# Two-layer transformer with attention and pooling branches and a mixture of experts

A Trainium2 kernel in raw Bass, and a series of changes to it. Each change is traced through the code, then its result is given.

Each engine runs its own instruction stream, and semaphores alone order them. The sync engine streams weight blocks into the two slots of `ring_w`; the scalar engine writes each chunk's high part to `w_hi` and the vector engine the remainder to `w_lo`. The tensor engine walks `PLAN` over four PSUM banks in rotation, where `bank_ready` announces a result and `bank_free` its evacuation. The expert phase then takes two experts at a time: one-hot matmuls gather the ranked tokens of two such pairs into `xe_t`, the up and down products follow, and `combine` adds the outputs into `acc`. `count_i` tells the engines of the expert phase through `more_rounds` how many further rounds the fullest expert needs.

## The inputs

The reference program's inputs, by name, type and shape:

~~~text
x: float32 [1, 256, 1024]
w_in: float32 [2, 1024, 6656]
rel_bias: float32 [2, 8, 513]
pool_w: float32 [2, 4, 128, 128]
pool_scale: float32 [2, 512]
lambda_q1: float32 [2, 64]
lambda_k1: float32 [2, 64]
lambda_q2: float32 [2, 64]
lambda_k2: float32 [2, 64]
subln_g: float32 [2, 128]
w_branch_a: float32 [2, 512, 1024]
w_branch_b: float32 [2, 512, 1024]
w_branch_c: float32 [2, 512, 1024]
w_out: float32 [2, 1024, 1024]
ln1_g: float32 [2, 1024]
ln1_b: float32 [2, 1024]
router_w: float32 [2, 1024, 64]
router_bias: float32 [2, 64]
expert_w_gate_up: float32 [2, 64, 1024, 512]
expert_w_down: float32 [2, 64, 256, 1024]
shared_w_gate_up: float32 [2, 1024, 512]
shared_w_down: float32 [2, 256, 1024]
ln2_g: float32 [2, 1024]
ln2_b: float32 [2, 1024]
~~~

## The kernel

This version passes the check below. Parts that the changes do not touch are left out, as marked.

~~~python
from contextlib import ExitStack
import concourse.bass as bass
from concourse import mybir
F32 = mybir.dt.float32
F32R = mybir.dt.float32r
BF16 = mybir.dt.bfloat16
I32 = mybir.dt.int32
ALU = mybir.AluOpType
ACT = mybir.ActivationFunctionType
AX = mybir.AxisListType.X
P = 128
D = 1024
KD = D // P
S = 256
TT = S // P
L = 2
CHUNK = 64
WIDTH = 512
KW = WIDTH // P
NE = 64
PAIRS = NE // 2
FE = 256
KF = FE // P
SLOTS = 64
USED = 56
ROUNDS = -(-S // USED)
GROUPS = 8
TOPK_GROUPS = 4
ROUTED_SCALE = 2.5
ALPHA = (2 * L) ** 0.25
LN_EPS = 1e-5
RMS_EPS = 1e-5
REL_CLIP = 256
NEG = -1e30
POOL_WINDOWS = (2, 4, 8, 16)
ROPE_THETA = 500000.0
ROPE_DIM = 16
CONST = {}
CONST_COLS = 0
for _name, _width in (("ident", P), ("cos", S), ("sin", S), ("rotate", P), ("mask", S), ("iota", SLOTS),
                      ("earlier", GROUPS * GROUPS), ("ones", P), ("ramp", 4 * 16), ("rounds", ROUNDS - 1), ("before", P)):
    CONST[_name] = (CONST_COLS, CONST_COLS + _width)
    CONST_COLS += _width
Z_BLOCKS = [("qa", 0), ("ka", 512), ("va", 1024), ("qc", 2048), ("kc", 2560), ("vc", 3072), ("ub", 1536),
            ("ga", 3584), ("ga", 4096), ("gb", 4608), ("gb", 5120), ("gc", 5632), ("gc", 6144)]
BLOCKS = ([("z", b) for b in range(9)] + [("branch", 0)] + [("z", 9), ("z", 10), ("branch", 1)]
          + [("z", 11), ("z", 12), ("branch", 2), ("out", 0), ("out", 1), ("shared_up", 0), ("shared_down", 0)])
NB = len(BLOCKS)
WBUFS = 3
UNITS = 8
def unit(i):
    return i // 4, (i % 4) // 2, i % 2
def plan():
    sc = lambda i: [("scores", i, 0), ("scores", i, 1)]
# ... lines 55 to 69 left out
PLAN = plan()
NT = len(PLAN)
INDEX = {task: n for n, task in enumerate(PLAN)}
RING = 4
CHUNKS = []
# ... lines 75 to 77 left out
NC = len(CHUNKS)
CHUNK_AT = {c: n for n, c in enumerate(CHUNKS)}
LAST_TASK = [("z", 2 * b + h, 0) if kind == "z" else ("branch", b, 2 * h + 1) for kind, b, h in CHUNKS]
AFTER_TASK = {task: n + WBUFS for n, task in enumerate(LAST_TASK) if n + WBUFS < NC}
def low_tasks():
    at = {}
    for task, n in AFTER_TASK.items():
        first = INDEX[task]
        last = first
        while last + 1 < NT and PLAN[last + 1][0] not in ("z", "branch"):
            last += 1
        inside = [PLAN[k] for k in range(first, last + 1) if PLAN[k][0] == "scores" and PLAN[k][2] == 1]
        at[inside[0] if inside else PLAN[last]] = n
    return at
LOW_AT = low_tasks()
assert len(LOW_AT) == len(AFTER_TASK)
BLOCK_OF_Z = {b: n for n, (kind, b) in enumerate(BLOCKS) if kind == "z"}
BLOCK_OF = {(kind, b): n for n, (kind, b) in enumerate(BLOCKS) if kind != "z"}
def build(nc, x, w_in, rel_bias, pool_w, pool_scale, lambda_q1, lambda_k1, lambda_q2, lambda_k2, subln_g,
# ... lines 97 to 99 left out
    with ExitStack() as ctx:
        def sb(name, shape, dt=F32):
            return ctx.enter_context(nc.sbuf_tensor(name, shape, dt))
        def sem(name):
            return ctx.enter_context(nc.semaphore(name))
# ... lines 105 to 125 left out
        rstd = sb("rstd", [P, TT])
        sel_b = sb("sel_b", [P, TT, NE], BF16)
        group_s = sb("group_s", [P, TT, GROUPS])
        group_r = sb("group_r", [P, TT, GROUPS])
        wsum = sb("wsum", [P, TT])
        count_f = sb("count_f", [P, 1])
        over = sb("over", [P, ROUNDS - 1])
        count_i = sb("count_i", [P, L], I32)
        slot_of = sb("slot_of", [P, TT, ROUNDS * NE])
        gate_f = sb("gate_f", [P, TT, NE])
        gate_parts = sb("gate_parts", [P, TT, NE, 2], F32R)
        turn_pick = sb("turn_pick", [P, TT, P + 8], F32R)
        onehot = sb("onehot", [P, TT, 2 * P], F32R)
        onehot_t = sb("onehot_t", [P, S], F32R)
        hid = sb("hid", [P, FE])
        hid_t = sb("hid_t", [P, KF, P])
        def region(name, size):
            first = (nc.sbuf_base + 31) // 32 * 32
            sb(name, [P, size // 4])
            return lambda n, offset, shape, dt=F32: nc.alloc_sbuf_tensor_at(n, shape, dt, offset=first + offset)
        KB = 1024
# ... lines 147 to 166 left out
        arena = sb("arena", [P, 20480])
        def view(at, *shape, dt=F32):
            size = 1
            for n in shape:
                size *= n
            words = size if dt == F32 else size // 2
            v = arena[:, at:at + words]
            if dt != F32:
                v = v.bitcast(dt)
            if len(shape) == 2:
                v = v.rearrange("p (a b) -> p a b", a=shape[0])
            elif len(shape) == 3:
                v = v.rearrange("p (a b c) -> p a b c", a=shape[0], b=shape[1])
            return v
        gu_b = view(0, 2, KD, 2 * FE)
        dn_b = view(8192, 2, KF, D)
        xg_hi, xg_lo = [nc.alloc_sbuf_tensor_at(name, [P, TT, KD, P], F32R, offset=arena_at + 4 * at)
                        for name, at in (("xg_hi", 12288), ("xg_lo", 14336))]
        xe_t = view(16384, KD, 4 * USED)
        y_hi = nc.alloc_sbuf_tensor_at("y_hi", [P, D], F32R, offset=arena_at + 4 * 18432)
        y_lo = nc.alloc_sbuf_tensor_at("y_lo", [P, D], F32R, offset=arena_at + 4 * 19456)
        gu = [gu_a[:], gu_b, ring_w[:].rearrange("p e (k n) -> p e k n", k=KD)]
        dn = [dn_a[:], dn_b, dn_c[:]]
        qa_t, ka_t, va = view(0, KW, S), view(1024, KW, S), view(2048, TT, WIDTH)
        qc_t, kc_t, vc = view(3072, KW, S), view(4096, KW, S), view(5120, TT, WIDTH)
        ub_t = view(6144, KW, S)
        probs = [view(7168, 4, S), view(8192, 4, S)]
        probs_t = view(9216, 4, 2, P)
        yc_t, mixed, pooled = view(11264, KW, S), view(12288, KW, S), view(13312, KW, S)
        bias_rev = view(14336, 8, S)
        yb_t = view(2048, KW, S)
        sig = view(0, KD, S)
        merged = view(18432, KD, S)
# ... lines 200 to 206 left out
        banks = [ctx.enter_context(nc.psum_tensor(f"bank{n}", [P, 512], F32)) for n in range(8)]
        acc = [[banks[2 * t + h] for h in range(2)] for t in range(TT)]
        bank_shared = acc[0]
        bank_gather, bank_even, bank_odd, bank_t = banks[4:8]
        def const(name):
            a, b = CONST[name]
            return cst[:, a:b]
# ... lines 214 to 278 left out
        def at(l, task):
            n = l * NT + INDEX[task]
            return n, n % RING, n // RING
        def bank(l, task):
            return banks[4 + at(l, task)[1]]
        def wait_task(eng, l, task):
            eng.wait_ge(bank_ready, at(l, task)[0] + 1)
        def wait_evac(eng, l, task):
            _, b, uses = at(l, task)
            eng.wait_ge(bank_free[b], uses + 1)
        def free(ins, l, task):
            ins.then_inc(bank_free[at(l, task)[1]], 1)
        def more_rounds(eng, l):
            eng.wait_ge(count_ready, l + 1)
            more = eng.value_load(count_i[0:1, l:l + 1], min_val=0, max_val=ROUNDS - 1)
            return eng.snap(more).with_bounds(min_val=0, max_val=ROUNDS - 1)
        def x_tile(t, j):
            return t[:, 4 * (j % 2):4 * (j % 2) + 4, P * (j // 2):P * (j // 2) + P]
        def chunk_in(n):
            kind, b, h = CHUNKS[n]
            if kind == "z":
                return ring_w[:, BLOCK_OF_Z[b] % 2, :].rearrange("p (k n) -> p k n", k=KD)[:, :, S * h:S * h + S]
            return ring_w[:, BLOCK_OF[kind, b] % 2, :].rearrange("p (k n) -> p k n", k=KW)[:, :, WIDTH * h:WIDTH * h + WIDTH]
        def chunk_part(buffers, n):
            part = buffers[n % WBUFS][:]
            return part if CHUNKS[n][0] == "z" else part.rearrange("p (k a) n -> p k (a n)", k=KW)
        HALVES = PAIRS // 2
        SIX, LONG = 6, 4
        SHORT_FROM = 2 + SIX * LONG
        IN_LONG = SHORT_FROM // 3 + 1
        assert SHORT_FROM % 3 == 2 and SHORT_FROM % 2 == 0 and SHORT_FROM < PAIRS
        def short_steps(more):
            return more * HALVES + (HALVES - SHORT_FROM // 2)
        def loads_before(l, shorts, slot):
            return l * (IN_LONG - 1) if slot == 2 else l * IN_LONG + shorts
        def norm_std(act, l, which, t):
            act.wait_ge(var_ready, TT * (2 * l + which) + t + 1)
            nc.scalar.activation(std[:, t:t + 1], mean_var[:, t, 1:2], ACT.Sqrt,
                                 bias=eps[:, 0:1]).then_inc(std_ready, 1)
        def load_ln(eng, l, which):
            g, b = ((ln1_g, ln1_b), (ln2_g, ln2_b))[which]
            eng.dma_start(ln_gb[:, 0, :], g[l].partition_broadcast(P)).then_inc(ln_in, 16)
            eng.dma_start(ln_gb[:, 1, :], b[l].partition_broadcast(P)).then_inc(ln_in, 16)
        def load_bias(eng, l):
            head = 2 * REL_CLIP + 1
            rows = bass.AP(tensor=rel_bias.tensor, offset=rel_bias.offset + l * 8 * head + REL_CLIP - P + 1,
                           ap=[[1, P], [head, 8], [1, S]])
            eng.dma_start(bias_rev, rows).then_inc(bias_in, 16)
        def load_params(eng, l):
            eng.dma_start(router_sb[:], router_w[l].rearrange("(p k) e -> p k e", k=KD)).then_inc(params_in, 16)
            eng.dma_start(pool_w_sb[:], pool_w[l].rearrange("g c d -> c g d")).then_inc(params_in, 16)
        block = ctx.enter_context(nc.Block())
        @block.sync
        def _(sp):
# ... lines 333 to 335 left out
            def load_block(l, n):
# ... lines 337 to 340 left out
                if bl >= 0:
                    if BLOCKS[before][0] in ("z", "branch"):
                        sp.wait_ge(w_lo_ready, NC * bl + CHUNK_AT[*BLOCKS[before], 1] + 1)
                    elif BLOCKS[before][0] == "shared_up":
                        sp.wait_ge(shared_up_done, 2 * (bl + 1))
                    elif BLOCKS[before][0] == "out":
                        sp.wait_ge(h_ready, 2 * TT * bl + TT * (BLOCKS[before][1] + 1))
                    else:
                        sp.wait_ge(shared_down, bl + 1)
# ... lines 350 to 369 left out
            def load_up(l, slot, pair, experts=(0, 2)):
                if slot == 2 and experts == (0, 2):
                    for e in range(2):
                        load_up(l, slot, pair, (e, e + 1))
                    return
                a, b = experts
                sp.dma_start(gu[slot][:, a:b], expert_w_gate_up[l, bass.ds(2 * pair + a, b - a)]
                             .rearrange("e (p k) n -> p e k n", k=KD)).then_inc(gu_in[slot], 16)
            def load_down(l, slot, pair):
                sp.dma_start(dn[slot], expert_w_down[l, bass.ds(2 * pair, 2)]
                             .rearrange("e (p k) n -> p e k n", k=KF)).then_inc(dn_in[slot], 16)
            def load_after(l, slot, pair, used):
                sp.wait_ge(up_done, used)
                sp.sem_inc(loads_cleared, 1)
                load_up(l, slot, pair)
                sp.wait_ge(y_done, 2 * used)
                sp.sem_inc(loads_cleared, 1)
                load_down(l, slot, pair)
            def load_consts():
                sp.dma_start(cst[:, P:], consts[:, P:CONST["before"][0]]).then_inc(const_in, 16)
                sp.dma_start(before_in, consts[:, CONST["before"][0]:]).then_inc(const_in, 16)
            def load_smalls():
                for l in range(L):
                    for n, vec in enumerate((lambda_q1, lambda_k1, lambda_q2, lambda_k2)):
                        sp.dma_start(lam_in[:, l, n, :], vec[l].partition_broadcast(P)).then_inc(small_in, 16)
                    sp.dma_start(rbias_sb[:, l, :], router_bias[l].partition_broadcast(P)).then_inc(small_in, 16)
                    with nc.allow_non_contiguous_dma(reason="a few hundred words, once"):
                        sp.dma_start(pool_s_sb[:, l], pool_scale[l].rearrange("(g p) -> p g", p=P)).then_inc(small_in, 16)
                        sp.dma_start(subln_sb[:, l:l + 1], subln_g[l].rearrange("(p a) -> p a", a=1)).then_inc(small_in, 16)
            start = 0
            for l in range(L):
# ... lines 401 to 421 left out
                load_down(l, 1, 1)
                sp.wait_ge(shared_up_done, 2 * (l + 1))
                load_up(l, 2, 2, (0, 1))
                sp.wait_ge(shared_down, l + 1)
# ... lines 426 to 443 left out
        def _(pool):
            for l in range(L):
                pool.wait_ge(bias_in, 16 * (l + 1))
                pool.memset(bias_rev[0:CHUNK, :, 0:CHUNK], NEG).then_inc(bias_masked, 1)
                for task in PLAN:
                    kind, i, j = task
                    if kind != "scores" or j == 0:
                        continue
                    g = l * UNITS + i
                    branch, qt, _ = unit(i)
                    W = P * (qt + 1)
                    p = probs[i % 2][:, :, 0:W]
                    pool.wait_ge(recip_ready, g + 1)
                    scale = recips[:, i % 2, :].unsqueeze(2).to_broadcast([P, 4, W])
                    ins = pool.tensor_tensor(p, p, scale, ALU.mult)
                    if branch == 0:
                        ins.then_inc(probs_ready, 1)
                    else:
                        ins.then_inc(scaled, 1)
                        pool.wait_ge(scaled, l * 4 + i - 3)
                        pool.tensor_tensor(p[:, 0::2, :], p[:, 0::2, :], p[:, 1::2, :], ALU.add).then_inc(probs_ready, 1)
        @block.scalar
        def _(act):
            def split_high(l, n):
                kind, b, h = CHUNKS[n]
                block = BLOCK_OF_Z[b] if kind == "z" else BLOCK_OF[kind, b]
                if (l, n) == (0, 0):
                    act.wait_ge(first_in, 16)
                elif h == 0 or (l, n) == (0, 1):
                    act.wait_ge(block_in[block % 2], 16 * (l * (NB // 2) + block // 2 + 1))
                nc.scalar.copy(chunk_part(w_hi, n), chunk_in(n)).then_inc(w_hi_ready, 1)
            start = 0
            for l in range(L):
                for task in PLAN:
# ... lines 478 to 530 left out
                    elif kind == "router":
                        wait_task(act, l, task)
                        free(nc.scalar.activation(score[:], b[:, 0:TT * NE].rearrange("p (t e) -> p t e", t=TT),
                                                  ACT.Exp, scale=-1.0), l, task)
                        act.wait_ge(shared_up_done, 2 * l + 1)
                        nc.scalar.activation(sh_silu, bank_shared[0][:].rearrange("p (c n) -> p c n", c=2),
                                             ACT.Silu).then_inc(sh_silu_ready, 1)
# ... lines 538 to 550 left out
                        nc.scalar.copy(y_hi_of[n][:], (yb_t, yc_t)[n - 1]).then_inc(y_hi_ready_of[n], 1)
                    if task in AFTER_TASK:
                        if kind == "branch":
                            wait_task(act, l, task)
                        split_high(l, AFTER_TASK[task])
                    if task == ("branch", 2, 3):
                        norm_std(act, l, 0, 0)
                    if task == ("xt", 1, 2):
                        act.wait_ge(ln_done, TT * 2 * l + TT)
                        load_ln(act, l, 1)
                if l + 1 < L:
                    load_params(act, l + 1)
                def gather_out(m, q):
                    act.wait_ge(gathered, 4 * m + q + 1)
                    nc.scalar.copy(xe_t[:, 2 * q:2 * q + 2, :],
                                   bank_gather[:, 0:8 * USED].rearrange("p (c n) -> p c n", c=2)).then_inc(xe_ready, 1)
                def pair_step(n, odd, following=None, last=False):
                    bank_up, bank_other = (bank_even, bank_odd)[::-1 if odd else 1]
                    if last and l + 1 < L:
                        for u in range(WBUFS):
                            split_high(l + 1, u)
                    act.wait_ge(up_done, n + 1)
                    nc.scalar.activation(hid[:], bank_up[:, 0:FE], ACT.Silu).then_inc(silu_ready, 1)
                    if following is not None:
                        for q in range(3):
                            gather_out(following, q)
                    for h in range(2):
                        act.wait_ge(y_done, 2 * n + h + 1)
                        nc.scalar.copy(y_hi[:, 512 * h:512 * h + 512], (bank_other, bank_up)[h][:]).then_inc(y_hi_ready, 1)
                    if following is not None:
                        gather_out(following, 3)
                for q in range(4):
                    gather_out(start, q)
                for n in range(2):
                    pair_step(2 * start + n, n, start + 1 if n else None)
                with act.Fori(0, LONG) as i:
                    for u in range(SIX):
                        pair_step(2 * start + SIX * i + 2 + u, u % 2,
                                  start + SIX // 2 * i + 2 + u // 2 if u % 2 else None)
                more = more_rounds(act, l)
                with act.Fori(0, short_steps(more) - 1) as i:
                    for u in range(2):
                        pair_step(2 * (i + start) + SHORT_FROM + u, u, i + start + SHORT_FROM // 2 + 1 if u else None)
                start = start + more * HALVES + HALVES
                pair_step(2 * start - 2, 0)
                pair_step(2 * start - 1, 1, last=True)
                if l + 1 < L:
                    load_bias(act, l + 1)
                for t in range(TT):
                    norm_std(act, l, 1, t)
        @block.vector
        def _(dve):
            steps = [0]
            def step(ins):
                ins.then_inc(dve_step, 1)
                steps[0] += 1
            def settle():
                dve.wait_ge(dve_step, steps[0])
            v = nc.vector
            def setup():
                dve.wait_ge(x_in[0], 32)
                dve.wait_ge(const_in, 32)
                v.tensor_copy(before_b[:], before_in).then_inc(setup_done, 1)
                v.tensor_copy(ones_b[:], const("ones")).then_inc(setup_done, 1)
                v.tensor_copy(turn_pick[:, :, 4:P + 4], ident.unsqueeze(1).to_broadcast([P, TT, P])).then_inc(setup_done, 1)
                v.memset(eps[:, 0:1], LN_EPS).then_inc(setup_done, 1)
                v.memset(eps[:, 1:2], RMS_EPS).then_inc(setup_done, 1)
                dve.wait_ge(setup_done, 5)
            def first_low():
                dve.wait_ge(w_hi_ready, 1)
                lo, full, hi = chunk_part(w_lo, 0), chunk_in(0), chunk_part(w_hi, 0)
                for c in range(2):
                    cols = slice(P * c, P * c + P)
                    v.tensor_tensor(lo[:, :, cols], full[:, :, cols], hi[:, :, cols].bitcast(F32),
                                    ALU.subtract).then_inc((first_low_ready, w_lo_ready)[c], 1)
            def split_low(l, n):
                dve.wait_ge(w_hi_ready, NC * l + n + 1)
                v.tensor_tensor(chunk_part(w_lo, n), chunk_in(n), chunk_part(w_hi, n).bitcast(F32),
                                ALU.subtract).then_inc(w_lo_ready, 1)
            def lambda_sums():
                dve.wait_ge(small_in, 16 * 7 * L)
                for l in range(L):
                    step(v.tensor_tensor(lam_in[:, l, 0::2, :], lam_in[:, l, 0::2, :], lam_in[:, l, 1::2, :], ALU.mult))
                    step(v.tensor_scalar(subln_sb[:, l:l + 1], subln_sb[:, l:l + 1], 1.0 - lambda_init[l], None, ALU.mult))
                settle()
                for l in range(L):
                    ins = v.tensor_reduce(lam_sum[:, l, :], lam_in[:, l, 0::2, :], AX, ALU.add)
                    if l < L - 1:
                        step(ins)
                ins.then_inc(lam_ready, 1)
            def lambdas():
                dve.wait_ge(lam_exp, 1)
                step(v.tensor_tensor(nlam[:], lam_sum[:, :, 1], lam_sum[:, :, 0], ALU.subtract))
                settle()
                for l in range(L):
                    step(v.tensor_scalar(nlam[:, l:l + 1], nlam[:, l:l + 1], -lambda_init[l], None, ALU.add))
            def norm(l, which):
                k = 2 * l + which
                dve.wait_ge(ln_in, 32 * (k + 1))
                for t in range(TT):
# ... lines 651 to 669 left out
                    v.scalar_tensor_tensor(out=row, in0=row, scalar=rstd[:, t:t + 1], in1=ln_gb[:, 1, :],
                                           op0=ALU.mult, op1=ALU.add).then_inc(ln_done, 1)
            def pool_windows(l):
                wait_evac(dve, l, ("z", 12, 0))
# ... lines 674 to 695 left out
            def route(l):
                wait_evac(dve, l, ("router", 0, 0))
                step(v.tensor_scalar(score[:], score[:], 1.0, None, ALU.add))
                settle()
# ... lines 700 to 741 left out
            def ranks(l):
                task = ("rank", 0, 0)
                b = bank(l, task)
                wait_task(dve, l, task)
                step(v.tensor_tensor(slot_of[:, :, 0:NE], b[:, 0:TT * NE].rearrange("p (t e) -> p t e", t=TT), sel[:],
                                     ALU.mult))
                free(v.tensor_reduce(count_f[:], b[:, TT * NE:(TT + 1) * NE], AX, ALU.max), l, task)
                settle()
                step(v.tensor_tensor(slot_of[:, :, 0:NE], slot_of[:, :, 0:NE], choice[:], ALU.add))
                settle()
# ... lines 752 to 762 left out
                step(v.tensor_copy(gate_parts[:, :, :, 0], gate_f[:]))
                settle()
                step(v.tensor_tensor(gate_parts[:, :, :, 1], gate_f[:], gate_parts[:, :, :, 0].bitcast(F32), ALU.subtract))
                settle()
            def later_rounds(l):
                wait_evac(dve, l, ("rank", 0, 0))
                step(v.tensor_tensor(over[:], count_f[:, 0:1].to_broadcast([P, ROUNDS - 1]), const("rounds"), ALU.is_gt))
                settle()
                step(v.tensor_reduce(count_f[:], over[:], AX, ALU.add))
                settle()
                v.tensor_scalar(count_i[:, l:l + 1], count_f[:], 0.0, None, ALU.add).then_inc(count_ready, 1)
                for r in range(1, ROUNDS):
                    step(v.tensor_scalar(slot_of[:, :, r * NE:(r + 1) * NE], slot_of[:, :, 0:NE], float(-USED * r), None,
                                         ALU.add))
                settle()
            def slots(col):
                iota = const("iota").unsqueeze(1).unsqueeze(1).to_broadcast([P, TT, 4, SLOTS])
                rank = slot_of[:, :, bass.ds(col, 4)].unsqueeze(3).to_broadcast([P, TT, 4, SLOTS])
                v.tensor_tensor(onehot[:].rearrange("p t (e c) -> p t e c", e=4), rank, iota,
                                ALU.is_equal).then_inc(s_ready, 1)
            def gates(col):
                for u in range(2):
                    v.tensor_copy(turn_pick[:, :, (P + 4) * u:(P + 4) * u + 4].rearrange("p t (e a) -> p t e a", e=2),
                                  gate_parts[:, :, bass.ds(col + 2 * u, 2), :]).then_inc(gates_ready, 1)
            start = 0
            for l in range(L):
                for task in PLAN:
# ... lines 790 to 808 left out
                    elif kind == "scores":
                        branch, qt, g = unit(i)
                        W = P * (qt + 1)
# ... lines 812 to 855 left out
                    elif kind == "rope":
# ... lines 857 to 866 left out
                        wait_evac(dve, l, task)
                        v.tensor_tensor(raw, plain, turned, ALU.add).then_inc(rope_ready, 1)
                    elif kind == "pool":
                        wait_task(dve, l, task)
# ... lines 871 to 918 left out
                    if task == ("router", 0, 0):
                        route(l)
                        dve.wait_ge(shared_up_done, 2 * (l + 1))
                        dve.wait_ge(sh_silu_ready, l + 1)
                        v.tensor_tensor(sh_t, sh_silu, bank_shared[1][:].rearrange("p (c n) -> p c n", c=2),
                                        ALU.mult).then_inc(sh_ready, 1)
                    if task == ("rank", 0, 0):
# ... lines 926 to 929 left out
                        later_rounds(l)
                def pair_step(n, odd, combined_before, following=None, last=False):
                    bank_up, bank_other = (bank_even, bank_odd)[::-1 if odd else 1]
                    dve.wait_ge(slots_turned, n + 1)
                    turned = bank_t[:, 0:TT * (P + 4)].rearrange("p (t n) -> p t n", t=TT)
                    for e in range(2):
                        rows = slice(SLOTS * e, SLOTS * e + SLOTS)
                        at_gate = P * odd + 2 * e
                        ins = v.tensor_reduce(gate_s[rows, :], turned[rows, :, at_gate:at_gate + 2],
                                              mybir.AxisListType.XY, ALU.add)
                    ins.then_inc(gate_s_ready, 1)
                    if following is not None:
                        slots(4 * following)
                        gates(4 * (following & (HALVES - 1)))
                    if last and l + 1 < L:
                        split_low(l + 1, 0)
                        split_low(l + 1, 1)
                    dve.wait_ge(gate_s_ready, n + 1)
                    dve.wait_ge(silu_ready, n + 1)
                    v.scalar_tensor_tensor(out=hid[:], in0=hid[:], scalar=gate_s[:, 0:1], in1=bank_up[:, FE:2 * FE],
                                           op0=ALU.mult, op1=ALU.mult).then_inc(hid_ready, 1)
                    dve.wait_ge(hid_turned, n + 1)
                    v.tensor_copy(hid_t[:], bank_up[:, 0:FE].rearrange("p (k n) -> p k n", k=KF)).then_inc(hid_t_ready, 1)
                    if combined_before is not None:
                        dve.wait_ge(combined, combined_before)
                    v.tensor_copy(onehot_t[:].rearrange("p (t n) -> p t n", t=TT),
                                  turned[:, :, 4 - 4 * odd:P + 4 - 4 * odd]).then_inc(onehot_t_ready, 1)
                    if last and l + 1 < L:
                        split_low(l + 1, 2)
                    for h in range(2):
                        dve.wait_ge(y_hi_ready, 2 * n + h + 1)
                        part = slice(512 * h, 512 * h + 512)
                        v.tensor_tensor(y_lo[:, part], (bank_other, bank_up)[h][:], y_hi[:, part].bitcast(F32),
                                        ALU.subtract).then_inc(y_ready, 1)
# ... lines 964 to 980 left out
        def _(pe):
            mm = nc.tensor.matmul
            def acquire(l, task):
                n, b, uses = at(l, task)
                if uses:
                    pe.wait_ge(bank_free[b], uses)
            def block_ready(l, n):
                pe.wait_ge(block_in[n % 2], 16 * (l * (NB // 2) + n // 2 + 1))
            def slot_of_block(n, k):
                return ring_w[:, n % 2, :].rearrange("p (k n) -> p k n", k=k)
            def route_tile(l, t):
                for g in (2 * t, 2 * t + 1):
                    wait_evac(pe, l, ("xt", 1, g))
                for k in range(KD):
                    ins = mm(bank(l, ("router", 0, 0))[:, NE * t:NE * t + NE], x_t[:, k, P * t:P * t + P],
                             router_sb[:, k, :], start=(k == 0), stop=(k == KD - 1))
                return ins
            def shared_up(half, t):
                weights = slot_of_block(BLOCK_OF["shared_up", 0], KD)
                tokens = slice(P * t, P * t + P)
                for c in range(2):
                    col = FE * half + P * c
                    for k in range(KD):
                        ins = mm(bank_shared[half][:, S * c + P * t:S * c + P * t + P], weights[:, k, col:col + P],
                                 x_t[:, k, tokens], start=(k == 0), stop=(k == KD - 1))
                return ins
            start = shorts = 0
            for l in range(L):
                for task in PLAN:
                    kind, i, j = task
                    if task == ("xt", 1, 0):
                        for h in range(2):
                            for t in range(TT):
                                n = BLOCK_OF["out", h]
                                if t == 0:
                                    block_ready(l, n)
                                for k in range(KD):
                                    if t == h == k % 2 == 0:
                                        pe.wait_ge(merged_ready, 4 * l + k // 2 + 1)
                                    ins = mm(acc[t][h][:], merged[:, k, P * t:P * t + P], slot_of_block(n, KD)[:, k, :],
                                             start=(k == 0), stop=(k == KD - 1))
                                ins.then_inc(h_ready, 1)
                    acquire(l, task)
                    b = bank(l, task)
                    if kind == "xt":
                        t = j // 2
                        if i == 0 and l == 0:
# ... lines 1028 to 1032 left out
                    elif kind == "z":
                        if i == 0:
                            for g in range(4):
                                wait_evac(pe, l, ("xt", 0, g))
                        n = CHUNK_AT["z", i // 2, i % 2]
                        hi, lo = chunk_part(w_hi, n), chunk_part(w_lo, n)
# ... lines 1039 to 1063 left out
                    elif kind == "scores":
                        branch, qt, g = unit(i)
                        W = P * (qt + 1)
# ... lines 1067 to 1117 left out
                    elif kind == "branch":
# ... lines 1119 to 1127 left out
                        for c in range(2):
                            cols = slice(P * (2 * (j % 2) + c), P * (2 * (j % 2) + c) + P)
                            for k in range(KW):
                                for a, w in ((0, 0), (0, 1), (1, 0)):
                                    ins = mm(b[:, S * c:S * c + S], w_parts[a][:, k, cols],
                                             (y_hi_of, y_lo_of)[w][i][:, k, :], start=(k == 0 and a + w == 0),
                                             stop=(k == KW - 1 and a == 1))
                    elif kind == "router":
                        ins = route_tile(l, 1)
                    elif kind == "rank":
                        pe.wait_ge(sel_ready, l + 1)
                        if l == 0:
                            pe.wait_ge(setup_done, 5)
                        mm(b[:, 0:NE], before_b[:], sel_b[:, 0, :], start=True, stop=True)
                        mm(b[:, NE:2 * NE], ones_b[:], sel_b[:, 0, :], start=True, stop=False)
                        mm(b[:, NE:2 * NE], before_b[:], sel_b[:, 1, :], start=False, stop=True)
                        mm(b[:, 2 * NE:3 * NE], ones_b[:], sel_b[:, 0, :], start=True, stop=False)
                        ins = mm(b[:, 2 * NE:3 * NE], ones_b[:], sel_b[:, 1, :], start=False, stop=True)
                    ins.then_inc(bank_ready, 1)
                    if task == ("xt", 1, 1):
                        acquire(l, ("router", 0, 0))
                        route_tile(l, 0)
                        block_ready(l, BLOCK_OF["shared_up", 0])
                        shared_up(0, 0)
                    elif task == ("xt", 1, 3):
                        shared_up(1, 0)
                    elif kind == "router":
                        for half in range(2):
                            shared_up(half, 1).then_inc(shared_up_done, 1)
                def gather(m, q):
                    if q == 0:
                        pe.wait_ge(s_ready, m + 1)
                    if q:
                        pe.wait_ge(xe_ready, 4 * m + q)
                    for c in range(2):
                        k = 2 * q + c
                        for t in range(TT):
                            for part in (xg_hi, xg_lo):
                                picked = onehot[:, t, :].rearrange("p (e s) -> p e s", e=4)[:, :, 0:USED]
                                ins = mm(bank_gather[:, 4 * USED * c:4 * USED * c + 4 * USED], part[:, t, k, :], picked,
                                         start=(t == 0 and part is xg_hi), stop=(t == TT - 1 and part is xg_lo))
                    ins.then_inc(gathered, 1)
                def down_shared(t, h):
                    n = BLOCK_OF["shared_down", 0]
                    for k in range(KF):
                        ins = mm(acc[t][h][:], sh_t[:, k, P * t:P * t + P],
                                 ring_w[:, n % 2, D * k + 512 * h:D * k + 512 * h + 512],
                                 start=(k == 0), stop=(k == KF - 1))
                    return ins
                def combine(half, last=False):
                    for t in range(TT):
                        for part in (y_hi, y_lo):
                            ins = mm(acc[t][half][:], onehot_t[:, P * t:P * t + P], part[:, 512 * half:512 * half + 512],
                                     start=False, stop=True, skip_group_check=True)
                        if last:
                            ins.then_inc(acc_done, 1)
                    return ins
                def pair_step(n, m, first, odd, slot, loads, last=False):
                    bank_up, bank_other = (bank_even, bank_odd)[::-1 if odd else 1]
                    cols = slice(P * odd, P * odd + P)
                    pe.wait_ge(gates_ready, 2 * m + 2)
                    if not first:
                        pe.wait_ge(onehot_t_ready, n)
                    for t in range(TT):
                        ins = mm(bank_t[:, (P + 4) * t:(P + 4) * t + P + 4], onehot[:, t, cols],
                                 turn_pick[:, t, 4 * odd:4 * odd + P + 4], start=True, stop=True)
                    ins.then_inc(slots_turned, 1)
                    pe.wait_ge(gu_in[slot], (32 if slot == 2 else 16) * loads)
                    if not first:
                        pe.wait_ge(y_ready, 2 * n - 1)
                    for k in range(KD):
                        if not odd and k % 2 == 0:
                            pe.wait_ge(xe_ready, 4 * m + k // 2 + 1)
                        for e in range(2):
                            c = USED * (2 * odd + e)
                            ins = mm(bank_up[SLOTS * e:SLOTS * e + USED, :], xe_t[:, k, c:c + USED],
                                     gu[slot][:, e, k, :], start=(k == 0), stop=(k == KD - 1))
                    ins.then_inc(up_done, 1)
                    if odd and not last:
                        gather(m + 1, 0)
                    if not first:
                        pe.wait_ge(y_ready, 2 * n)
                        combine(0)
                    pe.wait_ge(hid_ready, n + 1)
                    for k in range(KF):
                        ins = nc.tensor.transpose(bank_up[:, P * k:P * k + P], hid[:, k::KF], ident)
                    ins.then_inc(hid_turned, 1)
                    if odd and not last:
                        gather(m + 1, 1)
                    if not first:
                        combine(1).then_inc(combined, 1)
                    if odd and not last:
                        gather(m + 1, 2)
                    pe.wait_ge(hid_t_ready, n + 1)
                    pe.wait_ge(dn_in[slot], 16 * loads)
                    for h in range(2):
                        for k in range(KF):
                            for e in range(2):
                                ins = mm((bank_other, bank_up)[h][SLOTS * e:SLOTS * e + SLOTS, :],
                                         hid_t[:, k, SLOTS * e:SLOTS * e + SLOTS],
                                         dn[slot][:, e, k, 512 * h:512 * h + 512], start=(k == 0), stop=(k == KF - 1))
                        ins.then_inc(y_done, 1)
                    if odd and not last:
                        gather(m + 1, 3)
# ... lines 1232 to 1264 left out
def _constants():
    import numpy as np
    c = np.zeros((P, CONST_COLS), np.float32)
    def put(name, value):
        a, b = CONST[name]
        c[:, a:b] = value
# ... lines 1271 to 1276 left out
    for base in (0, CHUNK):
        for n in range(half):
            for at in (base + n, base + half + n):
                cos[at], sin[at] = np.cos(ang[:, n]), np.sin(ang[:, n])
            rotate[base + half + n, base + n] = -1.0
            rotate[base + n, base + half + n] = 1.0
    put("cos", cos)
    put("sin", sin)
    put("rotate", rotate)
    put("ident", np.eye(P, dtype=np.float32))
    mask = np.zeros((P, S), np.float32)
    mask[:CHUNK, S - CHUNK:] = NEG
    put("mask", mask)
    put("iota", np.where(np.arange(SLOTS) < USED, np.arange(SLOTS), 2.0 * S)[None, :])
    put("rounds", USED * np.arange(1.0, ROUNDS)[None, :])
    g = np.arange(GROUPS)
    put("earlier", (g[None, :] < g[:, None]).astype(np.float32).reshape(1, -1))
    put("before", (p[:, None] < p[None, :]).astype(np.float32))
    put("ones", 1.0)
    t = np.arange(16)
    put("ramp", np.concatenate([w / np.minimum(t + 1, w) for w in POOL_WINDOWS]).astype(np.float32)[None, :])
    return c
_INS = ["x", "w_in", "rel_bias", "pool_w", "pool_scale", "lambda_q1", "lambda_k1", "lambda_q2", "lambda_k2",
        "subln_g", "w_branch_a", "w_branch_b", "w_branch_c", "w_out", "ln1_g", "ln1_b", "router_w", "router_bias",
        "expert_w_gate_up", "expert_w_down", "shared_w_gate_up", "shared_w_down", "ln2_g", "ln2_b"]
def kernel(**inputs):
# ... lines 1303 to 1308 left out
    for name in _INS:
        a = _np.ascontiguousarray(inputs[name])
        arrays[f"in_{name}"] = a
        args.append(nc.dram_tensor(f"in_{name}", a.shape, _mybir.dt.from_np(a.dtype), kind="ExternalInput").ap())
    table = _constants()
    arrays["in_consts"] = table
    args.append(nc.dram_tensor("in_consts", table.shape, _mybir.dt.from_np(table.dtype), kind="ExternalInput").ap())
    args.append([0.8 - 0.6 * float(_np.exp(-0.3 * l)) for l in range(L)])
    args.append(nc.dram_tensor("out_0", (1, S, D), _mybir.dt.float32, kind="ExternalOutput").ap())
# ... lines 1318 to 1321 left out
~~~

## The check

Each version is built for the chip and then run in the instruction-level simulator with its race detector on. The run must end, and the outputs must be finite and agree with the reference within bounds. A version can fail by a data race (a PSUM bank conflict among them), a semaphore race, a deadlock, NaN or inf, wrong values, a read of memory that it has not written, or a refusal by the build. The simulator fills memory that was never written with NaN and refuses most reads of bytes that still belong to an earlier tile.

## Change 1, to the kernel above

~~~diff
--- before.py
+++ after.py
@@ -22,8 +22,7 @@
 FE = 256
 KF = FE // P
 SLOTS = 64
-USED = 56
-ROUNDS = -(-S // USED)
+ROUNDS = S // SLOTS
 GROUPS = 8
 TOPK_GROUPS = 4
 ROUTED_SCALE = 2.5
@@ -38,7 +37,7 @@
 CONST = {}
 CONST_COLS = 0
 for _name, _width in (("ident", P), ("cos", S), ("sin", S), ("rotate", P), ("mask", S), ("iota", SLOTS),
-                      ("earlier", GROUPS * GROUPS), ("ones", P), ("ramp", 4 * 16), ("rounds", ROUNDS - 1), ("before", P)):
+                      ("earlier", GROUPS * GROUPS), ("ones", P), ("ramp", 4 * 16), ("before", P)):
     CONST[_name] = (CONST_COLS, CONST_COLS + _width)
     CONST_COLS += _width
 Z_BLOCKS = [("qa", 0), ("ka", 512), ("va", 1024), ("qc", 2048), ("kc", 2560), ("vc", 3072), ("ub", 1536),
@@ -129,7 +128,6 @@
         group_r = sb("group_r", [P, TT, GROUPS])
         wsum = sb("wsum", [P, TT])
         count_f = sb("count_f", [P, 1])
-        over = sb("over", [P, ROUNDS - 1])
         count_i = sb("count_i", [P, L], I32)
         slot_of = sb("slot_of", [P, TT, ROUNDS * NE])
         gate_f = sb("gate_f", [P, TT, NE])
@@ -182,7 +180,7 @@
         dn_b = view(8192, 2, KF, D)
         xg_hi, xg_lo = [nc.alloc_sbuf_tensor_at(name, [P, TT, KD, P], F32R, offset=arena_at + 4 * at)
                         for name, at in (("xg_hi", 12288), ("xg_lo", 14336))]
-        xe_t = view(16384, KD, 4 * USED)
+        xe_t = view(16384, KD, 2 * P)
         y_hi = nc.alloc_sbuf_tensor_at("y_hi", [P, D], F32R, offset=arena_at + 4 * 18432)
         y_lo = nc.alloc_sbuf_tensor_at("y_lo", [P, D], F32R, offset=arena_at + 4 * 19456)
         gu = [gu_a[:], gu_b, ring_w[:].rearrange("p e (k n) -> p e k n", k=KD)]
@@ -290,8 +288,8 @@
             ins.then_inc(bank_free[at(l, task)[1]], 1)
         def more_rounds(eng, l):
             eng.wait_ge(count_ready, l + 1)
-            more = eng.value_load(count_i[0:1, l:l + 1], min_val=0, max_val=ROUNDS - 1)
-            return eng.snap(more).with_bounds(min_val=0, max_val=ROUNDS - 1)
+            most = eng.value_load(count_i[0:1, l:l + 1], min_val=0, max_val=S - 1)
+            return eng.snap(most >> 6).with_bounds(min_val=0, max_val=ROUNDS - 1)
         def x_tile(t, j):
             return t[:, 4 * (j % 2):4 * (j % 2) + 4, P * (j // 2):P * (j // 2) + P]
         def chunk_in(n):
@@ -563,7 +561,7 @@
                 def gather_out(m, q):
                     act.wait_ge(gathered, 4 * m + q + 1)
                     nc.scalar.copy(xe_t[:, 2 * q:2 * q + 2, :],
-                                   bank_gather[:, 0:8 * USED].rearrange("p (c n) -> p c n", c=2)).then_inc(xe_ready, 1)
+                                   bank_gather[:].rearrange("p (c n) -> p c n", c=2)).then_inc(xe_ready, 1)
                 def pair_step(n, odd, following=None, last=False):
                     bank_up, bank_other = (bank_even, bank_odd)[::-1 if odd else 1]
                     if last and l + 1 < L:
@@ -766,13 +764,9 @@
                 settle()
             def later_rounds(l):
                 wait_evac(dve, l, ("rank", 0, 0))
-                step(v.tensor_tensor(over[:], count_f[:, 0:1].to_broadcast([P, ROUNDS - 1]), const("rounds"), ALU.is_gt))
-                settle()
-                step(v.tensor_reduce(count_f[:], over[:], AX, ALU.add))
-                settle()
-                v.tensor_scalar(count_i[:, l:l + 1], count_f[:], 0.0, None, ALU.add).then_inc(count_ready, 1)
+                v.tensor_scalar(count_i[:, l:l + 1], count_f[:], -1.0, None, ALU.add).then_inc(count_ready, 1)
                 for r in range(1, ROUNDS):
-                    step(v.tensor_scalar(slot_of[:, :, r * NE:(r + 1) * NE], slot_of[:, :, 0:NE], float(-USED * r), None,
+                    step(v.tensor_scalar(slot_of[:, :, r * NE:(r + 1) * NE], slot_of[:, :, 0:NE], float(-SLOTS * r), None,
                                          ALU.add))
                 settle()
             def slots(col):
@@ -1163,8 +1157,7 @@
                         k = 2 * q + c
                         for t in range(TT):
                             for part in (xg_hi, xg_lo):
-                                picked = onehot[:, t, :].rearrange("p (e s) -> p e s", e=4)[:, :, 0:USED]
-                                ins = mm(bank_gather[:, 4 * USED * c:4 * USED * c + 4 * USED], part[:, t, k, :], picked,
+                                ins = mm(bank_gather[:, 2 * P * c:2 * P * c + 2 * P], part[:, t, k, :], onehot[:, t, :],
                                          start=(t == 0 and part is xg_hi), stop=(t == TT - 1 and part is xg_lo))
                     ins.then_inc(gathered, 1)
                 def down_shared(t, h):
@@ -1199,8 +1192,8 @@
                         if not odd and k % 2 == 0:
                             pe.wait_ge(xe_ready, 4 * m + k // 2 + 1)
                         for e in range(2):
-                            c = USED * (2 * odd + e)
-                            ins = mm(bank_up[SLOTS * e:SLOTS * e + USED, :], xe_t[:, k, c:c + USED],
+                            ins = mm(bank_up[SLOTS * e:SLOTS * e + SLOTS, :],
+                                     xe_t[:, k, P * odd + SLOTS * e:P * odd + SLOTS * e + SLOTS],
                                      gu[slot][:, e, k, :], start=(k == 0), stop=(k == KD - 1))
                     ins.then_inc(up_done, 1)
                     if odd and not last:
@@ -1287,8 +1280,7 @@
     mask = np.zeros((P, S), np.float32)
     mask[:CHUNK, S - CHUNK:] = NEG
     put("mask", mask)
-    put("iota", np.where(np.arange(SLOTS) < USED, np.arange(SLOTS), 2.0 * S)[None, :])
-    put("rounds", USED * np.arange(1.0, ROUNDS)[None, :])
+    put("iota", np.arange(SLOTS, dtype=np.float32)[None, :])
     g = np.arange(GROUPS)
     put("earlier", (g[None, :] < g[:, None]).astype(np.float32).reshape(1, -1))
     put("before", (p[:, None] < p[None, :]).astype(np.float32))
~~~

The change fills all SLOTS columns per expert instead of USED, derives ROUNDS from SLOTS, and replaces the comparison against const("rounds") with a shift of the largest count less one in more_rounds. Two things are to be checked: whether the wider xe_t ends in the arena before y_hi begins, and whether count_i shifted right by six equals the number of later rounds for every possible count.

`xe_t = view(16384, KD, 2 * P)` covers 8 × 256 = 2048 words of `arena`, from word 16384 up to 18432. Below it, `xg_lo` starts at 14336 and holds 2 × 8 × 128 = 2048 words, so it ends at 16384; above it, `y_hi` is placed at 18432. The wider buffer fills the gap exactly. Its source fits as well: `gather` writes 256 columns for each of two `c`, 512 fp32 in all, which is one 2 KiB bank, and `gather_out` splits `bank_gather` into the same two runs of 256.

The reduce that writes `count_f` increments `bank_free`, and `later_rounds` opens with `wait_evac(dve, l, ("rank", 0, 0))` before it stores the largest count less one. For a count c from 1 to 256 the stored value is 0 to 255, inside `max_val=S - 1`. Shifted by six, counts 1–64 give 0, 65–128 give 1, 129–192 give 2 and 193–256 give 3. `ROUNDS` is 4, rounds 1 to 3 subtract `SLOTS * r`, and `iota` matches ranks 0–63, so those are exactly the later rounds needed.

Verdict: it passes the check.

Result: the version passed the check.

## Change 2, to the kernel above

~~~diff
--- before.py
+++ after.py
@@ -22,7 +22,7 @@
 FE = 256
 KF = FE // P
 SLOTS = 64
-USED = 56
+USED = 64
 ROUNDS = -(-S // USED)
 GROUPS = 8
 TOPK_GROUPS = 4
@@ -290,8 +290,8 @@
             ins.then_inc(bank_free[at(l, task)[1]], 1)
         def more_rounds(eng, l):
             eng.wait_ge(count_ready, l + 1)
-            more = eng.value_load(count_i[0:1, l:l + 1], min_val=0, max_val=ROUNDS - 1)
-            return eng.snap(more).with_bounds(min_val=0, max_val=ROUNDS - 1)
+            most = eng.value_load(count_i[0:1, l:l + 1], min_val=0, max_val=S - 1)
+            return eng.snap(most >> 6).with_bounds(min_val=0, max_val=ROUNDS - 1)
         def x_tile(t, j):
             return t[:, 4 * (j % 2):4 * (j % 2) + 4, P * (j // 2):P * (j // 2) + P]
         def chunk_in(n):
@@ -766,11 +766,7 @@
                 settle()
             def later_rounds(l):
                 wait_evac(dve, l, ("rank", 0, 0))
-                step(v.tensor_tensor(over[:], count_f[:, 0:1].to_broadcast([P, ROUNDS - 1]), const("rounds"), ALU.is_gt))
-                settle()
-                step(v.tensor_reduce(count_f[:], over[:], AX, ALU.add))
-                settle()
-                v.tensor_scalar(count_i[:, l:l + 1], count_f[:], 0.0, None, ALU.add).then_inc(count_ready, 1)
+                v.tensor_scalar(count_i[:, l:l + 1], count_f[:], -1.0, None, ALU.add).then_inc(count_ready, 1)
                 for r in range(1, ROUNDS):
                     step(v.tensor_scalar(slot_of[:, :, r * NE:(r + 1) * NE], slot_of[:, :, 0:NE], float(-USED * r), None,
                                          ALU.add))
~~~

The change sets USED to 64, stores the largest expert count less one in count_i, and has more_rounds shift that value right by six. Two things are to be checked: whether the shifted count gives exactly the later rounds that steps of USED in slot_of require, and whether bank_gather and xe_t hold 4 * USED columns per k without reaching past the bank or into y_hi.

`ROUNDS = -(-S // USED)` becomes 4, and the `put("iota", ...)` line keeps all 64 values, since every index is below `USED`. Round r subtracts 64r from `slot_of`, so an expert with c tokens needs (c − 1) // 64 later rounds. The reduce that writes the largest c to `count_f` increments `bank_free`, and `wait_evac(dve, l, ("rank", 0, 0))` precedes the store of c − 1. With c from 1 to 256 the stored value is 0 to 255, within `max_val=S - 1`, and `most >> 6` is that same quotient, 0 to 3.

`gather` writes 256 columns at `4 * USED * c`, so the second run ends at column 512, the bank's edge. The Trainium skill's PSUM page says a starting matmul clears the bank's written bits but not its data; all four matmuls of `c` = 0 are issued before `c` = 1 starts, so their sums stay. `xe_t` takes 8 × 256 = 2048 words from 16384 and ends at 18432, where `y_hi` begins. The last slice in `pair_step` is columns 192 to 256, the row's end.

Verdict: it passes the check.

Result: the version passed the check.

## Change 3, to the kernel above

~~~diff
--- before.py
+++ after.py
@@ -1009,8 +1009,8 @@
                 for task in PLAN:
                     kind, i, j = task
                     if task == ("xt", 1, 0):
-                        for h in range(2):
-                            for t in range(TT):
+                        for t in range(TT):
+                            for h in range(2):
                                 n = BLOCK_OF["out", h]
                                 if t == 0:
                                     block_ready(l, n)
@@ -1133,7 +1133,21 @@
                                              (y_hi_of, y_lo_of)[w][i][:, k, :], start=(k == 0 and a + w == 0),
                                              stop=(k == KW - 1 and a == 1))
                     elif kind == "router":
-                        ins = route_tile(l, 1)
+                        for g in range(4):
+                            wait_evac(pe, l, ("xt", 1, g))
+                        for t in range(TT):
+                            for k in range(KD):
+                                ins = mm(b[:, NE * t:NE * t + NE], x_t[:, k, P * t:P * t + P], router_sb[:, k, :],
+                                         start=(k == 0), stop=(k == KD - 1))
+                    elif kind == "shared":
+                        n = BLOCK_OF["shared_up", 0]
+                        if i == 0:
+                            block_ready(l, n)
+                        for c in range(2):
+                            col = FE * i + P * c
+                            for k in range(KD):
+                                ins = mm(b[:, S * c:S * c + S], slot_of_block(n, KD)[:, k, col:col + P], x_t[:, k, :],
+                                         start=(k == 0), stop=(k == KD - 1))
                     elif kind == "rank":
                         pe.wait_ge(sel_ready, l + 1)
                         if l == 0:
@@ -1144,16 +1158,6 @@
                         mm(b[:, 2 * NE:3 * NE], ones_b[:], sel_b[:, 0, :], start=True, stop=False)
                         ins = mm(b[:, 2 * NE:3 * NE], ones_b[:], sel_b[:, 1, :], start=False, stop=True)
                     ins.then_inc(bank_ready, 1)
-                    if task == ("xt", 1, 1):
-                        acquire(l, ("router", 0, 0))
-                        route_tile(l, 0)
-                        block_ready(l, BLOCK_OF["shared_up", 0])
-                        shared_up(0, 0)
-                    elif task == ("xt", 1, 3):
-                        shared_up(1, 0)
-                    elif kind == "router":
-                        for half in range(2):
-                            shared_up(half, 1).then_inc(shared_up_done, 1)
                 def gather(m, q):
                     if q == 0:
                         pe.wait_ge(s_ready, m + 1)
@@ -1163,8 +1167,7 @@
                         k = 2 * q + c
                         for t in range(TT):
                             for part in (xg_hi, xg_lo):
-                                picked = onehot[:, t, :].rearrange("p (e s) -> p e s", e=4)[:, :, 0:USED]
-                                ins = mm(bank_gather[:, 4 * USED * c:4 * USED * c + 4 * USED], part[:, t, k, :], picked,
+                                ins = mm(bank_gather[:, 2 * P * c:2 * P * c + 2 * P], part[:, t, k, :], onehot[:, t, :],
                                          start=(t == 0 and part is xg_hi), stop=(t == TT - 1 and part is xg_lo))
                     ins.then_inc(gathered, 1)
                 def down_shared(t, h):
@@ -1185,7 +1188,7 @@
                 def pair_step(n, m, first, odd, slot, loads, last=False):
                     bank_up, bank_other = (bank_even, bank_odd)[::-1 if odd else 1]
                     cols = slice(P * odd, P * odd + P)
-                    pe.wait_ge(gates_ready, 2 * m + 2)
+                    pe.wait_ge(gates_ready, m + 1)
                     if not first:
                         pe.wait_ge(onehot_t_ready, n)
                     for t in range(TT):
~~~

The change reorders the output matmuls by tile, moves router and shared-up matmuls into task branches, removes the shared_up calls, widens gather's columns, and lowers the gates_ready wait. Two things are to be checked: whether the h_ready count that load_block awaits still means the out block has been fully read, and whether shared_up_done still receives every increment its waiters need.

`BLOCKS` holds `("out", 0)` at index 16 and `("shared_up", 0)` at 18, and `slot_of_block` takes `n % 2`, so both use slot 0 of `ring_w`. For a slot that held an `"out"` block, `load_block` waits for `2 * TT * bl + TT * (BLOCKS[before][1] + 1)`, which is 2 for `("out", 0)` in the first layer. That counts `TT` groups per `h`. With `t` outermost, the first two `ins.then_inc(h_ready, 1)` come from (t, h) = (0, 0) and (0, 1). The Trainium skill's TensorE page has matmuls complete in program order, so a count of 2 does not cover the eight matmuls of (1, 0), which read slot 0. The sync engine is released there, and its DMA overwrites those weights: a data race.

The removed `shared_up(half, 1).then_inc(shared_up_done, 1)` gave two increments per layer, as waits such as `2 * (l + 1)` expect; the new branch ends in `bank_ready`. That second fault would starve its waiters, but the scalar and vector engines wait for it at the `"router"` task, whose matmuls follow the `("xt", 1, g)` evacuations. The overwrite falls during the output matmuls, before those tasks.

Verdict: it fails with a data race.

Result: the version failed with a data race.

~~~text
RaceCondition: Single-core race (core 0)
WRITE(ring_w) without proper synchronization with prior op READ(ring_w) which is PE instruction #1689, but this WRITE is only synchronized with PE instructions through #1688. The current op is SDMA packets on HWDGE queue of SP (qSPDynamicHW) engines 0,1,2,3,4,5,6,7,8,9,10,11,12,13,14,15 (#45 on engine 0).
Prior Instruction I-5449 :  PE Matmult out=[dt.float32@bank2_set:[[512, 128], [1, 512]]] in=[dt.float32@ring_w_set:[[8192, 128], [1, 512]], dt.float32@arena_set+18560:[[20480, 128], [1, 128]]] start_tensor_calc=True stop_tensor_calc=False tile_size=(128, 128) tile_position=(0, 0) 
[cut]
~~~
